# A change to a kernel

A Trainium2 kernel in Tile. Each change is traced through the code before it is run; then its result is given, and at the end why.

## The inputs

From the reference program:

~~~python
D_MODEL = 2048
BATCH = 1
SEQ = 512
DEPTH = 2
HEAD_DIM = 128
RET_HEADS = 6
RET_W = RET_HEADS * HEAD_DIM
RET_CHUNK = 128
DIFF_HEADS = 4
DIFF_QK = HEAD_DIM // 2
DIFF_W = DIFF_HEADS * HEAD_DIM
Q_BLOCK = 128
LRU_W = 768
LRU_BLOCKS = 8
LRU_BW = LRU_W // LRU_BLOCKS
CONV_W = 4
LRU_C = 8.0
D_MIX = RET_W + DIFF_W + LRU_W
SPLIT_SIZES = (RET_W, RET_W, RET_W, RET_W,
               DIFF_W, DIFF_W, DIFF_W, DIFF_W,
               LRU_W, LRU_W)
D_IN = sum(SPLIT_SIZES)
ROPE_THETA = 10000.0
EPS = 1e-6
kernel_name = "hybrid_retention_diffattn_rglru_block"
_drawn_inputs = setup_inputs
def setup_inputs(seed: int = 0) -> dict:
    key = jax.random.key(seed)
    ks = jax.random.split(key, 20)
    f32 = jnp.float32
    x = jax.random.normal(ks[0], (BATCH, SEQ, D_MODEL), f32)
    positions = jnp.broadcast_to(jnp.arange(SEQ, dtype=jnp.int32), (BATCH, SEQ))
    pre_norm_g = 1.0 + 0.05 * jax.random.normal(ks[1], (DEPTH, D_MODEL), f32)
    w_in = jax.random.normal(ks[2], (DEPTH, D_MODEL, D_IN), f32) * (D_MODEL ** -0.5)
    diff_lambda_q1 = 0.1 * jax.random.normal(ks[3], (DEPTH, DIFF_QK), f32)
    diff_lambda_k1 = 0.1 * jax.random.normal(ks[4], (DEPTH, DIFF_QK), f32)
    diff_lambda_q2 = 0.1 * jax.random.normal(ks[5], (DEPTH, DIFF_QK), f32)
    diff_lambda_k2 = 0.1 * jax.random.normal(ks[6], (DEPTH, DIFF_QK), f32)
    diff_subln_g = 1.0 + 0.05 * jax.random.normal(ks[7], (DEPTH, HEAD_DIM), f32)
    lru_conv_w = jax.random.normal(ks[8], (DEPTH, CONV_W, LRU_W), f32) * (CONV_W ** -0.5)
    lru_conv_b = 0.01 * jax.random.normal(ks[9], (DEPTH, LRU_W), f32)
    lru_wa = jax.random.normal(ks[10], (DEPTH, LRU_BLOCKS, LRU_BW, LRU_BW), f32) * (LRU_BW ** -0.5)
    lru_ba = 0.01 * jax.random.normal(ks[11], (DEPTH, LRU_W), f32)
    lru_wx = jax.random.normal(ks[12], (DEPTH, LRU_BLOCKS, LRU_BW, LRU_BW), f32) * (LRU_BW ** -0.5)
    lru_bx = 0.01 * jax.random.normal(ks[13], (DEPTH, LRU_W), f32)
    u = jax.random.uniform(ks[14], (DEPTH, LRU_W), f32, minval=0.9, maxval=0.999)
    s = u ** (1.0 / LRU_C)
    lru_lambda = jnp.log(s) - jnp.log1p(-s)
    w_out = jax.random.normal(ks[15], (DEPTH, D_MIX, D_MODEL), f32) * (D_MIX ** -0.5)
    post_norm_g = 1.0 + 0.05 * jax.random.normal(ks[16], (DEPTH, D_MODEL), f32)
    return {"x": x, "positions": positions, "pre_norm_g": pre_norm_g, "w_in": w_in,
            "diff_lambda_q1": diff_lambda_q1, "diff_lambda_k1": diff_lambda_k1,
            "diff_lambda_q2": diff_lambda_q2, "diff_lambda_k2": diff_lambda_k2,
            "diff_subln_g": diff_subln_g, "lru_conv_w": lru_conv_w, "lru_conv_b": lru_conv_b,
            "lru_wa": lru_wa, "lru_ba": lru_ba, "lru_wx": lru_wx, "lru_bx": lru_bx,
            "lru_lambda": lru_lambda, "w_out": w_out, "post_norm_g": post_norm_g}
def setup_inputs(seed=0):
    import zlib
    import numpy as np
    out = dict(_drawn_inputs(seed))
    spreads = {}
    factors = {'lru_ba': 49.682, 'lru_bx': 29.224}
    for name, (base, spread) in spreads.items():
        noise = np.random.default_rng([zlib.crc32(name.encode()), seed]).standard_normal(out[name].shape)
        drawn = base * np.exp(spread * noise) if base else spread * noise
        out[name] = __import__('jax').numpy.asarray(drawn.astype(out[name].dtype))
    for name, factor in factors.items():
        out[name] = (out[name] * factor).astype(out[name].dtype)
    return out
~~~

## The kernel

This version passes the check below. Parts that the changes do not touch are left out, as marked.

~~~python
import math
from collections import deque
from itertools import chain
from contextlib import ExitStack
from fractions import Fraction
import numpy as np
import concourse.bass as bass
import concourse.tile as tile
from concourse import mybir
from concourse._compat import with_exitstack
F32 = mybir.dt.float32
F32R = mybir.dt.float32r
# ... lines 13 to 16 left out
AX = mybir.AxisListType
PSUM = bass.MemoryType.PSUM
DRAM = bass.MemoryType.DRAM
P = 128
DM = 2048
S = 512
DEPTH = 2
NK = DM // P
NT = S // P
D_MIX = 2048
RET_H = 6
DIFF_H = 4
LRU_W = 768
# ... lines 30 to 44 stand in the diff
_INV_RET = [
    1065353216, 1063071321, 1061099790, 1059396409, 1057924709, 1056341746, 1054144565, 1052246229,
    1050606087, 1049189025, 1047353397, 1045237791, 1043409929, 1041830679, 1040466226, 1038387316,
# ... lines 48 to 60 left out
def _pieces(scale, bits, count):
    rest = Fraction(62831853071795864769252867665590057683943387987502, 10 ** 49) * scale
    unit = Fraction(2) ** int(rest).bit_length()
    out = []
    for _ in range(count):
        unit /= 2 ** bits
        q = rest // unit * unit
        rest -= q
# ... lines 69 to 77 stand in the diff
    V, A, G, T = nc.vector, nc.scalar, nc.gpsimd, nc.tensor
    ctx.enter_context(tc.manual_schedule(engines={mybir.EngineType.SP}))
    const = ctx.enter_context(tc.tile_pool(name="const", bufs=1))
    up = ctx.enter_context(tc.tile_pool(name="up", bufs=NU))
    wp = ctx.enter_context(tc.tile_pool(name="wp", bufs=WBUFS))
    tp = ctx.enter_context(tc.tile_pool(name="tp", bufs=8))
    pb = ctx.enter_context(tc.tile_pool(name="pb", bufs=4, space=PSUM))
    pm = ctx.enter_context(tc.tile_pool(name="pm", bufs=3, space=PSUM))
    pa = ctx.enter_context(tc.tile_pool(name="pa", bufs=1, space=PSUM))
    dp = ctx.enter_context(tc.tile_pool(name="dp", bufs=1, space=DRAM))
    uid = [0]
    def nm(s):
        uid[0] += 1
        return f"{s}_{uid[0]}"
    def U(s, dt=F32):
        return up.tile([P, S], dt, tag="u", name=nm(s))
    def tiny(s, n):
        t = tp.tile([P, 32], F32, tag="tiny", name=nm(s))
        return t[:, :n]
    def SM(s):
        return pm.tile([P, S], F32, tag="sm", name=nm(s))
# ... lines 99 to 104 stand in the diff
    mret = cmt[:, CM_RET:CM_RET + P]
    pp = []
    for l in range(DEPTH):
        pp.append(const.tile([P, PP_N], F32, name=f"pp{l}"))
    nc.scalar.dma_start(pp[0], ppar[0])
    mhalf = const.tile([P, 8], F32, name="mhalf")
    G.memset(mhalf, -0.5)
# ... lines 112 to 139 stand in the diff
        for _ in range(n):
            for g in list(side)[:1]:
                try:
                    next(g)
                except StopIteration:
                    side.remove(g)
# ... lines 146 to 192 stand in the diff
    sin_d = const.tile([P, S], F32, name="sin_d")
    magic = 12582912.0
    def tables():
        pi_ = U("posi", I32)
        nc.sync.dma_start(pi_, pos.rearrange("b s -> (b s)").partition_broadcast(P))
        nc.sync.dma_start(cpt, cp)
        nc.sync.dma_start(pp[1], ppar[1])
# ... lines 200 to 255 left out
    ssy = const.tile([P, NT, 4], F32, name="ssy")
    msy = const.tile([P, NT], F32, name="msy")
    rstd = const.tile([P, NT], F32, name="rstd")
    junk = const.tile([P, S], F32, name="junk")
    lamneg = const.tile([P, DEPTH], F32, name="lamneg")
    lruc = const.tile([P, DEPTH, LRU_T], F32, name="lruc")
    subg = const.tile([P, DEPTH], F32, name="subg")
# ... lines 263 to 266 left out
    def layer_params(l):
        lam_init = 0.8 - 0.6 * math.exp(-0.3 * l)
        lq = U("lq")
        nc.sync.dma_start(lq[:, :256], lamqk[l].partition_broadcast(P))
        d = tiny("dots", 2)
        for j in range(2):
            V.tensor_tensor(lq[:, 256 + 64 * j:320 + 64 * j], lq[:, 128 * j:128 * j + 64],
                            lq[:, 128 * j + 64:128 * j + 128], op=ALU.mult)
            V.tensor_reduce(d[:, j:j + 1], lq[:, 256 + 64 * j:320 + 64 * j], op=ALU.add, axis=AX.X)
        yield
        two = tiny("two", 8)
        V.memset(two, 2.0)
        log2e = 1.4426950408889634
        V.tensor_scalar(d, d, log2e, None, op0=ALU.mult)
        e = tiny("e", 2)
        G.tensor_tensor(e, two[:, :2], d, op=ALU.pow)
        yield
        V.tensor_tensor(lamneg[:, l:l + 1], e[:, 1:2], e[:, 0:1], op=ALU.subtract)
        V.tensor_scalar(lamneg[:, l:l + 1], lamneg[:, l:l + 1], -lam_init, None, op0=ALU.add)
        V.tensor_scalar(subg[:, l:l + 1], pp[l][:, PP_SUB:PP_SUB + 1], 1.0 - lam_init, None, op0=ALU.mult)
        lam = pp[l][:, PP_LAM:PP_LAM + LRU_T]
        na = tiny("na", LRU_T)
        V.tensor_scalar(na, lam, -1.0, None, op0=ALU.mult)
        V.tensor_tensor(na, na, lam, op=ALU.min)
        V.tensor_scalar(na, na, log2e, None, op0=ALU.mult)
        u = tiny("u", LRU_T)
        G.tensor_tensor(u, two[:, :LRU_T], na, op=ALU.pow)
        yield
        den = tiny("den", LRU_T)
        V.tensor_scalar(den, u, 2.0, None, op0=ALU.add)
        V.reciprocal(den, den)
        V.tensor_tensor(u, u, den, op=ALU.mult)
        s2 = tiny("s2", LRU_T)
        V.tensor_tensor(s2, u, u, op=ALU.mult)
        acc = tiny("acc", LRU_T)
        V.tensor_scalar(acc, s2, 1.0 / 19, 1.0 / 17, op0=ALU.mult, op1=ALU.add)
        for n in (15, 13, 11, 9, 7, 5, 3, 1):
            V.tensor_tensor(acc, acc, s2, op=ALU.mult)
            V.tensor_scalar(acc, acc, 1.0 / n, None, op0=ALU.add)
        V.tensor_tensor(acc, acc, u, op=ALU.mult)
        mn = tiny("mn", LRU_T)
        V.tensor_scalar(mn, lam, 0.0, None, op0=ALU.min)
        V.scalar_tensor_tensor(acc, acc, -2.0, mn, op0=ALU.mult, op1=ALU.add)
        V.tensor_scalar(lruc[:, l, :], acc, 8.0, None, op0=ALU.mult)
        yield
    def layer_rstd(st):
        ss = tiny("ss", NT)
        V.tensor_reduce(ss, ssx, op=ALU.add, axis=AX.X)
        rsqrt_mean(rstd, ss, DM, NT)
        yield
        ps = SM("rsb")
        for tb in range(NT):
# ... lines 319 to 325 left out
    def lead(n):
        for _ in range(n):
            yield
    def ready():
        prepared[0] = True
        yield
# ... lines 332 to 334 left out
    def rope(st, raw, dst, key, kind):
        yield from wait_ready()
# ... lines 337 to 345 left out
        (G if kind == 'ret' else V).tensor_tensor(raw, raw, t2, op=ALU.add)
# ... lines 347 to 351 left out
    def stack(st, nat, h, kind):
        lo_, hi_ = slice(0, 64), slice(64, 128)
# ... lines 354 to 372 left out
    def evac_rope(st, ps, dst, key, kind):
        raw = U("qk")
        V.tensor_tensor(raw, ps, st["rsb"], op=ALU.mult)
        side.append(rope(st, raw, dst, key, kind))
    def diff_attention(l, st):
        dv = st["dv"]
        st["dod"] = {}
        units = [(i, h) for i in range(NT) for h in range(DIFF_H)]
        s0s, s1s, wts, accs, pws = {}, {}, {}, {}, {}
        def stage_a(i, h):
# ... lines 383 to 401 left out
            for c, sums in ((0, s0s[i]), (1, s1s[i])):
                p = U("pr")
                A.activation(p[:, :n], sc[c][:, :n], AF.Exp, bias=mx[:, c:c + 1], scale=0.125,
                             accum_out=sums[:, h:h + 1])
# ... lines 406 to 411 left out
        def stage_b(i, h):
# ... lines 413 to 417 left out
            wt = U("wT")
            A.copy(wt[:, :n], ps[:, :n])
            wts[i, h] = wt
        def stage_c(i, h):
            if h == 0:
                accs[i] = pa.tile([P, S], F32, tag="acc", name=nm("acc"))
            wt = wts.pop((i, h))
# ... lines 425 to 427 left out
            if h == DIFF_H - 1:
# ... lines 429 to 432 left out
                ss = tiny("dss", 4)
# ... lines 434 to 444 left out
        for n in range(len(units) + 2):
            if n < len(units):
                stage_a(*units[n])
            if 0 <= n - 1 < len(units):
                stage_b(*units[n - 1])
            if 0 <= n - 2 < len(units):
                stage_c(*units[n - 2])
# ... lines 452 to 463 stand in the diff
        return s
    def evac_dg(st):
        def f(tb, ps):
            s = silu_gate(ps, tb, S, "dgs")
            V.scalar_tensor_tensor(s, ps, rstd[:, tb:tb + 1], s, op0=ALU.mult, op1=ALU.mult)
            st["dg"][tb] = s
        return f
    def diff_final(l, st):
        for tb in range(NT):
            V.tensor_tensor(st["dod"][tb], st["dod"][tb], st["dg"][tb], op=ALU.mult)
        yield
        for h in range(DIFF_H):
# ... lines 476 to 485 stand in the diff
        wts = []
        for g in range(2):
            raw, hi, lo = U("gwr"), U("gwh", F32R), U("gwl", F32R)
            nw = 4 * BW
            nc.sync.dma_start(raw[:BW, :nw], gw[l, hf, g])
            A.copy(hi[:BW, :nw], raw[:BW, :nw])
            V.tensor_tensor(lo[:BW, :nw], raw[:BW, :nw], hi[:BW, :nw], op=ALU.subtract)
            wts.append((hi, lo))
# ... lines 494 to 496 left out
        for j in range(3):
            t = 3 * hf + j
            lx = st["lx"][t]
# ... lines 500 to 508 left out
            lo = U("xl", F32R)
# ... lines 510 to 515 left out
        for g in range(2):
            wh, wl = wts[g]
            for b in range(4):
                ps = SM("gate")
                cols = slice(b * BW, (b + 1) * BW)
# ... lines 521 to 554 left out
    def evac_lx(st, ps, t):
        o = U("lx")
        V.tensor_tensor(o, ps, st["rsb"], op=ALU.mult)
        st["lx"][t] = o
    def evac_lg(st, ps, t):
        o = U("lg")
        V.tensor_tensor(o, ps, st["rsb"], op=ALU.mult)
        s = U("lgs")
# ... lines 563 to 579 stand in the diff
                     start=True, stop=True)
        pk = SM("rk")
        for n in range(NT - 1):
            T.transpose(pk[:, n * P:(n + 1) * P], k[:, n * P:(n + 1) * P], ident)
        sT = U("sT")
        V.scalar_tensor_tensor(sT.rearrange("p (n i) -> p n i", n=NT), ps.rearrange("p (n i) -> p n i", n=NT),
                               cpt[:, CP_KW + h:CP_KW + h + 1], mret[:, None, :].to_broadcast([P, NT, P]),
                               op0=ALU.mult, op1=ALU.mult)
        kn = U("kn")
        A.activation(kn[:, :384], pk[:, :384], AF.Identity, scale=cpt[:, CP_KD + h:CP_KD + h + 1])
# ... lines 590 to 609 left out
        A.activation(sq, po, AF.Square)
        ss = tiny("rss", 4)
        V.tensor_reduce(ss, sq.rearrange("p (n e) -> p n e", n=NT), op=ALU.add, axis=AX.X)
        V.tensor_scalar(ss, ss, cpt[:, CP_G2 + h:CP_G2 + h + 1], EPS, op0=ALU.mult, op1=ALU.add)
        f = tiny("rf", 4)
        G.tensor_tensor(f, ss, mhalf[:, :4], op=ALU.pow)
        V.tensor_scalar(f, f, cpt[:, CP_G1 + h:CP_G1 + h + 1], None, op0=ALU.mult)
        o = U("ro")
# ... lines 618 to 661 stand in the diff
            for n in range(4):
                t = U("xr")
                nc.sync.dma_start(t, src[tb * P:(tb + 1) * P, n * S:(n + 1) * S])
                st["xr"][tb, n] = t
                if n % 2:
                    yield
    def squares(st, tbs):
        for t in tbs:
            for q in range(4):
# ... lines 671 to 700 stand in the diff
        rs, y, xr = st["ry"][tb], st["y"][tb, n], st["xr"].pop((tb, n))
        if last and n == 3:
            A.activation(y, y, AF.Identity, scale=rs)
            G.tensor_tensor(y, y, xr, op=ALU.add)
        else:
            V.scalar_tensor_tensor(y, y, rs, xr, op0=ALU.mult, op1=ALU.add)
# ... lines 707 to 746 stand in the diff
                i = base + b
                if i < 6:
                    evac_lx(st, ps, i)
                else:
# ... lines 751 to 784 stand in the diff
        xts[k] = U("xT")
        nc.sync.dma_start(xts[k], xt[k * P:(k + 1) * P, :])
    def start_h(k):
        hi, lo = U("hhi", F32R), U("hlo", F32R)
        g = pp[0][:, PP_G + k:PP_G + k + 1]
# ... lines 790 to 795 stand in the diff
        for k in range(NK):
            j = int(k % NPOOL == 1)
            sq = U("xsq")
            A.activation(sq, xts[k], AF.Square)
            if j in acc:
                (V, G)[j].tensor_tensor(acc[j], acc[j], sq, op=ALU.add)
            else:
                acc[j] = sq
            if k % 2:
                yield
        ps = SM("ssx")
        for tb in range(NT):
            for j in range(2):
                T.matmul(ps[:, tb:tb + 1], lhsT=acc[j][:, tb * P:(tb + 1) * P], rhs=ones,
                         start=(j == 0), stop=(j == 1))
        V.tensor_copy(ssx[:, :, 0], ps[:, :NT])
        V.memset(ssx[:, :, 1:], 0.0)
        yield from layer_rstd(st)
# ... lines 814 to 816 left out
    for n in range(NWARM):
        T.matmul(wps, lhsT=warm[:, :P], rhs=warm, start=(n == 0), stop=(n == NWARM - 1))
    V.tensor_copy(junk[:, :1], wps[:, :1])
    for k in range(NK):
        if k % 2 == 0 and k // 2 in XLEAD:
            ensure(XLEAD[k // 2])
        if k > 1:
            load_xt(k)
        start_h(k)
# ... lines 826 to 844 stand in the diff
    f32 = np.float32
    idx = np.arange(P, dtype=np.float64)
    lg = np.log1p(-np.power(2.0, -5.0 - np.arange(RET_H)))
    cp = np.zeros((P, CP_N), f32)
    cp[:64, CP_INV] = np.array(_INV_RET, np.uint32).view(f32)
    cp[64:96, CP_INV] = np.array(_INV_DIFF, np.uint32).view(f32)
    cp[96:128, CP_INV] = np.array(_INV_DIFF, np.uint32).view(f32)
    cp[:, CP_SGN] = np.where(np.arange(P) >= 96, -1.0, 1.0)
# ... lines 853 to 863 left out
def _lru_order():
    order = []
    for hf in range(2):
# ... lines 867 to 870 left out
def _param_block(inp, lru):
    f32 = np.float32
    pp = np.zeros((DEPTH, P, PP_N), f32)
# ... lines 874 to 876 left out
    for col, name in ((PP_CB, "lru_conv_b"), (PP_BA, "lru_ba"), (PP_BX, "lru_bx"), (PP_LAM, "lru_lambda")):
        v = np.asarray(inp[name])[:, lru]
        pp[:, :, col:col + LRU_T] = v.reshape(DEPTH, LRU_T, P).transpose(0, 2, 1)
    pp[:, :, PP_SUB] = np.asarray(inp["diff_subln_g"])
    for g, name in enumerate(("lru_ba", "lru_bx")):
        for hf in range(2):
            pp[:, :BW, PP_SB + 2 * g + hf] = np.asarray(inp[name])[:, (4 * hf + 3) * BW:(4 * hf + 4) * BW]
    return pp
def _gate_blocks(inp):
# ... lines 886 to 891 stand in the diff
    return w.transpose(0, 4, 1, 3, 2, 5).reshape(d, c // S, r // (2 * P), P, 2 * S)
def kernel(**inputs):
    import concourse.bacc as _bacc
    from concourse.bass_utils import run_bass_kernel_spmd as _run
    cp, cm = _constants()
# ... lines 897 to 904 stand in the diff
        "in_xt": x[0].T,
        "in_pos": np.asarray(inputs["positions"]),
        "in_ppar": _param_block(inputs, lru),
        "in_lamqk": lam,
        "in_w_in": _chunks(w_in[:, :, cols]),
        "in_gw": _gate_blocks(inputs),
        "in_w_out": _chunks(w_out[:, rows, :]),
        "in_postg": np.asarray(inputs["post_norm_g"]),
# ... lines 913 to 917 left out
    args = [nc.dram_tensor(k, v.shape, mybir.dt.from_np(v.dtype), kind="ExternalInput").ap()
            for k, v in arrays.items()]
    args.append(nc.dram_tensor("out_0", (1, S, DM), F32, kind="ExternalOutput").ap())
# ... lines 921 to 924 left out
~~~

## The check

Each version is built for the chip and then run in the instruction-level simulator with its race detector on. The run must end, and the outputs must be finite and agree with the reference within bounds. A version can fail by a data race, a semaphore race, a deadlock, NaN or inf, wrong values, a read of memory that it has not written, or a refusal by the build. The simulator fills memory that was never written with NaN and refuses most reads of bytes that still belong to an earlier tile. Tile gives a tile its slot at its first write; tiles of one tag take their slots in the order in which the code first writes them, while other ready work may be reordered; a deadlock over slots is found when the kernel is built.

## Change 1, to the kernel above

~~~diff
--- before.py
+++ after.py
@@ -30,15 +30,16 @@
 LRU_T = LRU_W // P
 BW = 96
 EPS = 1e-6
-NU = 77
+NU = 75
 WBUFS = 3
+RBUFS = 4
 NWARM = 9
 NPOOL = 4
 LEAD, SLEAD, RLEAD = 4, 8, 6
-DEFER = 3
 HP = 300
 XLEAD = {0: 0, 1: 1, 2: 2, 4: 3, 5: 4, 6: 5}
-C_RQ, C_RV, C_RG, C_DQ, C_DK, C_DV, C_DG, C_LX = 0, 1536, 2304, 3072, 3584, 4096, 4608, 5120
+(G_DV, G_V, G_G, G_VG, G_DQ, G_DK, G_LX, G_LX1, G_LX2, G_R0, G_R1, G_R2, G_DG) = range(13)
+K_LRU, K_RET, K_DIFF = (0, 1, 8, 9, 2, 3), (10, 11, 4, 5, 12, 13), (6, 7, 14, 15)
 PP_G, PP_CW, PP_CB, PP_BA, PP_BX, PP_LAM, PP_SUB, PP_SB, PP_N = 0, 16, 40, 46, 52, 58, 64, 65, 69
 CP_INV, CP_SGN, CP_KW, CP_KD, CP_G1, CP_G2, CP_N = 0, 1, 2, 8, 14, 20, 26
 CM_ID, CM_RET, CM_DIFF, CM_N = 0, 128, 256, 768
@@ -69,9 +70,17 @@
         out.append(float(q))
     return out
 class Pass:
-    def __init__(self, form, wsrc, kts, banks, act, evac, defer=False):
-        self.form, self.wsrc, self.kts = form, wsrc, kts
-        self.banks, self.act, self.evac, self.defer = banks, act, evac, defer
+    def __init__(self, form, wsrc, act, evac):
+        self.form, self.wsrc, self.act, self.evac = form, wsrc, act, evac
+class Pair:
+    def __init__(self, w1, w2, act, sums, out1, out2):
+        self.w, self.act, self.sums, self.out = (w1, w2), act, sums, (out1, out2)
+        self.x, self.b22 = {}, {}
+A11_B11, A12_B21, S1_T1, S2_T2, S4_B22, S3_T3, A22_T4 = range(7)
+SUM_OF = {S1_T1: 0, S2_T2: 1, S4_B22: 3, S3_T3: 2}
+UNITS = ([(A11_B11, c) for c in range(4)] + [(A12_B21, c) for c in range(4)] + [(S1_T1, c) for c in range(4)]
+         + [(s, c) for c in range(4) for s in (S2_T2, S4_B22)]
+         + [(S3_T3, c) for c in range(4)] + [(A22_T4, c) for c in range(4)])
 @with_exitstack
 def tile_hybrid_trunk(ctx, tc, x, xt, pos, ppar, lamqk, w_in, gw, w_out, postg, cp, cm, out):
     nc = tc.nc
@@ -99,6 +108,9 @@
     x2 = x.rearrange("b s d -> (b s) d")
     out2 = out.rearrange("b s d -> (b s) d")
     xs = dp.tile([S, DM], F32, name="xs")
+    sums_in = [dp.tile([4, 4, 2, P, S], F32R, name=f"sums_in{l}") for l in range(DEPTH)]
+    sums_out = [dp.tile([4, 4, 2, P, S], F32R, name=f"sums_out{l}") for l in range(DEPTH)]
+    vg = [dp.tile([S, 3 * S], F32, name=f"vg{l}") for l in range(DEPTH)]
     cmt = const.tile([P, CM_N], F32, name="cmt")
     cpt = const.tile([P, CP_N], F32, name="cpt")
     ident = cmt[:, CM_ID:CM_ID + P]
@@ -112,28 +124,73 @@
     ones = const.tile([P, 1], F32, name="ones")
     G.memset(ones, 1.0)
     A.activation(ones, ones, AF.Identity)
-    passes = []
-    chunk_list = []
-    chunk_tiles = {}
+    units = []
+    unit_tiles = {}
     loaded = [0]
     last_copy = [None]
-    def load_chunk(i):
-        p, c = chunk_list[i]
-        raw = wp.tile([P, 2, S], F32, tag="raw", name=nm("raw"))
-        hi = wp.tile([P, 2, S], F32R, tag="whi", name=nm("whi"))
-        lo = wp.tile([P, 2, S], F32R, tag="wlo", name=nm("wlo"))
-        src = p.wsrc[c].rearrange("p (k c) -> p k c", k=2)
-        for a, b in (((0, 1), (1, 2)) if i == 0 else ((0, 2),)):
-            if i == 0:
-                load_xt(a)
-            nc.sync.dma_start(raw[:, a:b, :], src[:, a:b, :])
-            last_copy[0] = A.copy(hi[:, a:b, :], raw[:, a:b, :])
-            V.tensor_tensor(lo[:, a:b, :], raw[:, a:b, :], hi[:, a:b, :], op=ALU.subtract)
-        chunk_tiles[i] = (hi, lo)
+    def load_raw(src):
+        raw = wp.tile([P, 2, S], F32, tag="raw", name=nm("raw"), bufs=RBUFS)
+        nc.sync.dma_start(raw, src.rearrange("p (k c) -> p k c", k=2))
+        return raw
+    def split_tiles():
+        return (wp.tile([P, 2, S], F32R, tag="whi", name=nm("whi")),
+                wp.tile([P, 2, S], F32R, tag="wlo", name=nm("wlo")))
+    def split(hi, lo, raw):
+        last_copy[0] = A.copy(hi, raw)
+        V.tensor_tensor(lo, raw, hi, op=ALU.subtract)
+    def load_first(p):
+        src = p.wsrc[0].rearrange("p (k c) -> p k c", k=2)
+        raw = wp.tile([P, 2, S], F32, tag="raw", name=nm("raw"), bufs=RBUFS)
+        hi, lo = split_tiles()
+        for a in range(2):
+            load_xt(a)
+            nc.sync.dma_start(raw[:, a:a + 1, :], src[:, a:a + 1, :])
+            split(hi[:, a:a + 1, :], lo[:, a:a + 1, :], raw[:, a:a + 1, :])
+        return hi, lo
+    def load_pair_unit(p, s, c):
+        w1, w2 = p.w
+        sums = None
+        if s in SUM_OF:
+            sums = U("sh", F32R), U("sl", F32R)
+            assert (SUM_OF[s], c) in p.sums.written
+            for part in range(2):
+                nc.sync.dma_start(sums[part], p.sums.dram[SUM_OF[s], c, part])
+        hi, lo = split_tiles()
+        if s in (A11_B11, S1_T1, S2_T2, A22_T4):
+            if s == A11_B11:
+                p.x[c] = [U("wx"), U("wx")]
+                for kk in range(2):
+                    nc.sync.dma_start(p.x[c][kk], w1[c][:, kk * S:(kk + 1) * S])
+            else:
+                raw = load_raw(w2[c] if s == S1_T1 else w2[c + 4] if s == S2_T2 else w1[c + 4])
+                if s == S2_T2:
+                    p.b22[c] = raw
+                for kk in range(2):
+                    G.tensor_tensor(p.x[c][kk], p.x[c][kk], raw[:, kk, :], op=ALU.add)
+            for kk in range(2):
+                split(hi[:, kk, :], lo[:, kk, :], p.x[c][kk])
+            if s == A22_T4:
+                del p.x[c]
+        elif s == S3_T3:
+            raw, more = load_raw(w2[c]), load_raw(w2[c + 4])
+            G.tensor_tensor(raw, raw, more, op=ALU.add)
+            split(hi, lo, raw)
+        else:
+            split(hi, lo, p.b22.pop(c) if s == S4_B22 else load_raw(w1[c + 4]))
+        return hi, lo, sums
     def ensure(i):
-        while loaded[0] <= min(i, len(chunk_list) - 1):
+        while loaded[0] <= min(i, len(units) - 1):
+            n = loaded[0]
+            p, u = units[n]
             with tc.high_priority(HP):
-                load_chunk(loaded[0])
+                if isinstance(p, Pair):
+                    unit_tiles[n] = load_pair_unit(p, *u)
+                elif n == 0:
+                    unit_tiles[n] = load_first(p)
+                else:
+                    hi, lo = split_tiles()
+                    split(hi, lo, load_raw(p.wsrc[u]))
+                    unit_tiles[n] = hi, lo
             loaded[0] += 1
     side = deque()
     def pump(n=1):
@@ -146,47 +203,133 @@
     def drain():
         while side:
             pump()
-    cbase = [0]
+    ubase = [0]
     def run_pass(p):
-        nb = len(p.banks)
-        ps = {b: pb.tile([P, S], F32, tag="big", name=nm("big")) for b in p.banks}
-        nch = len(p.kts) // 2
-        base = cbase[0]
-        cbase[0] += nch
-        cnt = {b: 0 for b in p.banks}
-        total = len(p.kts) * 3
+        ps = {b: pb.tile([P, S], F32, tag="big", name=nm("big")) for b in range(4)}
+        base = ubase[0]
+        ubase[0] += 8
         def mm(c, b):
-            hi, lo = chunk_tiles[base + c]
+            hi, lo = unit_tiles[base + c]
             for kk in range(2):
-                ah, al = p.act[p.kts[2 * c + kk]]
-                for wt, at in ((hi, ah), (hi, al), (lo, ah)):
+                ah, al = p.act[2 * c + kk]
+                for n, (wt, at) in enumerate(((hi, ah), (hi, al), (lo, ah))):
                     if p.form == "A":
                         lhsT, rhs = wt[:, kk, b * P:(b + 1) * P], at
                     else:
                         lhsT, rhs = at[:, b * P:(b + 1) * P], wt[:, kk, :]
-                    T.matmul(ps[b], lhsT=lhsT, rhs=rhs, start=(cnt[b] == 0), stop=(cnt[b] == total - 1))
-                    cnt[b] += 1
-            if cnt[b] == total:
+                    T.matmul(ps[b], lhsT=lhsT, rhs=rhs, start=(c == kk == n == 0), stop=(c == 7 and kk == 1 and n == 2))
+            if c == 7:
                 with tc.high_priority(HP):
                     p.evac(b, ps[b])
-        order = []
-        rest = 0
-        if p.defer:
-            order += [(c, b) for c in range(DEFER) for b in p.banks[:2]]
-            order += [(c, b) for b in p.banks[2:] for c in range(DEFER)]
-            rest = DEFER
-        tail = nch - (2 if nb == 4 else 3)
-        for c in range(rest, tail):
-            order += [(c, b) for b in p.banks]
-        for b in p.banks:
-            order += [(c, b) for c in range(tail, nch)]
+        order = [(c, b) for c in range(6) for b in range(4)]
+        order += [(c, b) for b in range(4) for c in (6, 7)]
         for n, (c, b) in enumerate(order):
-            ensure(base + max(c, n // nb) + 2)
+            ensure(base + max(c, n // 4) + 2)
             mm(c, b)
             if n % 2 == 1:
                 pump()
-        for c in range(nch):
-            del chunk_tiles[base + c]
+        for c in range(8):
+            del unit_tiles[base + c]
+    def run_pair(p):
+        base = ubase[0]
+        ubase[0] += len(UNITS)
+        ps, c1, c5 = {}, {}, {}
+        lo_, hi_ = slice(0, 256), slice(256, 512)
+        def stationary(s, c, kk, part, sums):
+            if s in SUM_OF:
+                return sums[part][:, kk * 256:(kk + 1) * 256]
+            k = 2 * c + kk + (0 if s == A11_B11 else 8)
+            return p.act[k][part][:, hi_ if s == A22_T4 else lo_]
+        def evac(s, t, x):
+            o1, o2 = p.out
+            if s == A11_B11:
+                c1[t] = U("c1")
+                A.copy(c1[t], x)
+            elif s == A12_B21:
+                e = U("e")
+                V.tensor_tensor(e, x, c1[t], op=ALU.add)
+                o1(t, e)
+            elif s == S1_T1:
+                c5[t] = U("c5")
+                A.copy(c5[t], x)
+            elif s == S2_T2:
+                V.tensor_tensor(c1[t], x, c1[t], op=ALU.subtract)
+                V.tensor_tensor(c5[t], c5[t], c1[t], op=ALU.add)
+            elif s == S4_B22:
+                e = U("e")
+                V.tensor_tensor(e, x, c5[t], op=ALU.add)
+                o2(t, e)
+            elif s == S3_T3:
+                V.tensor_tensor(c5[t], c5[t], x, op=ALU.subtract)
+                V.tensor_tensor(c1[t], x, c1[t], op=ALU.subtract)
+                o2(2 + t, c5.pop(t))
+            else:
+                V.tensor_tensor(c1[t], x, c1[t], op=ALU.add)
+                o1(2 + t, c1.pop(t))
+        for n, (s, c) in enumerate(UNITS):
+            ensure(base + n + 3)
+            hi, lo, sums = unit_tiles.pop(base + n)
+            for t in range(2):
+                if c == 0:
+                    ps[s, t] = pb.tile([P, S], F32, tag="big", name=nm("big"))
+                for kk in range(2):
+                    ah, al = (stationary(s, c, kk, part, sums)[:, t * P:(t + 1) * P] for part in range(2))
+                    for m, (wt, at) in enumerate(((hi, ah), (hi, al), (lo, ah))):
+                        T.matmul(ps[s, t], lhsT=at, rhs=wt[:, kk, :], start=(c == kk == m == 0),
+                                 stop=(c == 3 and kk == 1 and m == 2))
+                if c == 3:
+                    with tc.high_priority(HP):
+                        evac(s, t, ps.pop((s, t)))
+            pump(2)
+    class Sums:
+        def __init__(self, dram, f):
+            self.dram, self.f, self.made, self.written = dram, f, {}, set()
+        def make(self, c, n, eng):
+            f, made = self.f, self.made
+            t = made[c, n] = U("sf")
+            def minus(dst, a, b):
+                if isinstance(a, tuple):
+                    eng.tensor_tensor(dst, a[0], b, op=ALU.subtract)
+                    eng.tensor_tensor(dst, dst, a[1], op=ALU.add)
+                else:
+                    eng.tensor_tensor(dst, a, b, op=ALU.subtract)
+            for kk in range(2):
+                cols = slice(kk * 256, (kk + 1) * 256)
+                (a11, a21), (a12, a22) = f[2 * c + kk], f[2 * c + kk + 8]
+                if n == 0:
+                    minus(t[:, cols], a21, a22)
+                elif n == 1:
+                    minus(t[:, cols], a11, made[c, 0][:, cols])
+                elif n == 2:
+                    minus(t[:, cols], a11, a21)
+                else:
+                    minus(t[:, cols], a12, made[c, 1][:, cols])
+            hi, lo = U("sfh", F32R), U("sfl", F32R)
+            A.copy(hi, t)
+            eng.tensor_tensor(lo, t, hi, op=ALU.subtract)
+            for part, x in enumerate((hi, lo)):
+                nc.gpsimd.dma_start(self.dram[n, c, part], x)
+            self.written.add((n, c))
+            if n == 3:
+                del made[c, 0], made[c, 1], made[c, 3]
+            if n == 2:
+                del made[c, 2]
+                for k in (2 * c, 2 * c + 1, 2 * c + 8, 2 * c + 9):
+                    del f[k]
+        def rest(self, eng):
+            for c in range(4):
+                for n in (1, 3):
+                    self.make(c, n, eng)
+                    yield
+            for c in range(4):
+                self.make(c, 2, eng)
+                yield
+        def chunk(self, c, eng):
+            for n in (0, 1, 3, 2):
+                self.make(c, n, eng)
+                yield
+    def halves(x):
+        return x[:, :256], x[:, 256:]
     cos_r = const.tile([P, S], F32, name="cos_r")
     sin_r = const.tile([P, S], F32, name="sin_r")
     cos_d = const.tile([P, S], F32, name="cos_d")
@@ -452,12 +595,34 @@
             yield
             if units[min(n, 15)][0] >= 2:
                 yield
-    def evac_dv(st):
-        def f(tb, ps):
-            t = U("dv")
-            A.activation(t, ps, AF.Identity, scale=rstd[:, tb:tb + 1])
-            st["dv"][tb] = t
+    def out_dv(st):
+        def f(tb, e):
+            def task():
+                A.activation(e, e, AF.Identity, scale=rstd[:, tb:tb + 1])
+                st["dv"][tb] = e
+                yield
+            side.append(task())
         return f
+    def out_vg(l, block, gate0):
+        def f(tb, e):
+            def task():
+                r = rstd[:, tb:tb + 1]
+                if gate0:
+                    V.tensor_scalar(e[:, :gate0], e[:, :gate0], r, None, op0=ALU.mult)
+                if gate0 < S:
+                    s = U("rgs")
+                    A.activation(s[:, gate0:], e[:, gate0:], AF.Sigmoid, scale=r)
+                    V.scalar_tensor_tensor(e[:, gate0:], e[:, gate0:], r, s[:, gate0:], op0=ALU.mult, op1=ALU.mult)
+                nc.gpsimd.dma_start(vg[l][tb * P:(tb + 1) * P, block * S:(block + 1) * S], e)
+                yield
+            side.append(task())
+        return f
+    def load_vg(l, h, gate):
+        t = U("rvg")
+        col = (gate * S + h * P) if h < 4 else 2 * S + gate * 256 + (h - 4) * P
+        nc.sync.dma_start(t.rearrange("p (n e) -> p n e", n=NT),
+                          vg[l].rearrange("(n p) c -> p n c", p=P)[:, :, col:col + P])
+        return t
     def silu_gate(ps, tb, width, name):
         s = U(name)
         A.activation(s[:, :width], ps, AF.Sigmoid, scale=rstd[:, tb:tb + 1])
@@ -476,10 +641,9 @@
             ps = SM("dT")
             for tb in range(NT):
                 T.transpose(ps[:, tb * P:(tb + 1) * P], st["dod"][tb][:, h * P:(h + 1) * P], ident)
-            hi, lo = U("mhi", F32R), U("mlo", F32R)
-            A.activation(hi, ps, AF.Identity, scale=subg[:, l:l + 1])
-            V.scalar_tensor_tensor(lo, ps, subg[:, l:l + 1], hi, op0=ALU.mult, op1=ALU.subtract)
-            st["mix"][6 + h] = (hi, lo)
+            m = U("mf")
+            A.activation(m, ps, AF.Identity, scale=subg[:, l:l + 1])
+            mixed(l, st, K_DIFF[h], m)
             yield
     def lru_half(l, st, hf):
         pr = pp[l]
@@ -563,17 +727,16 @@
         A.activation(s, o, AF.Sigmoid)
         G.tensor_tensor(s, s, o, op=ALU.mult)
         st["lg"][t] = s
-    def lru_final(st):
+    def lru_final(l, st):
         for t in range(LRU_T):
             m = st["lh"][t]
             V.tensor_tensor(m, m, st["lg"][t], op=ALU.mult)
-            hi, lo = U("mhi", F32R), U("mlo", F32R)
-            A.copy(hi, m)
-            V.tensor_tensor(lo, m, hi, op=ALU.subtract)
-            st["mix"][10 + t] = (hi, lo)
+            mixed(l, st, K_LRU[t], m)
             yield
     def ret_head(l, st, h):
-        q, k, v = st["rq"][h], st["rk"][h], st["rv"][h]
+        v = load_vg(l, h, 0)
+        yield
+        q, k = st["rq"][h], st["rk"][h]
         ps = SM("rs")
         for n in range(NT):
             T.matmul(ps[:, n * P:(n + 1) * P], lhsT=k[:, n * P:(n + 1) * P], rhs=q[:, n * P:(n + 1) * P],
@@ -618,44 +781,33 @@
         V.tensor_tensor(o.rearrange("p (n e) -> p n e", n=NT), po.rearrange("p (n e) -> p n e", n=NT),
                         f[:, :, None].to_broadcast([P, NT, P]), op=ALU.mult)
         st["ro"][h] = o
-        del st["rq"][h], st["rk"][h], st["rv"][h]
+        del st["rq"][h], st["rk"][h]
         yield
     def ret_all(l, st, heads):
         for h in heads:
             yield from ret_head(l, st, h)
-    def ret_final(st, heads):
+    def ret_final(l, st, heads):
         for h in heads:
+            g = load_vg(l, h, 1)
+            yield
             o = st["ro"].pop(h)
-            G.tensor_tensor(o, o, st["rg"][h], op=ALU.mult)
+            G.tensor_tensor(o, o, g, op=ALU.mult)
             ps = SM("rT")
             for tb in range(NT):
                 T.transpose(ps[:, tb * P:(tb + 1) * P], o[:, tb * P:(tb + 1) * P], ident)
-            hi, lo = U("mhi", F32R), U("mlo", F32R)
-            A.copy(hi, ps)
-            V.tensor_tensor(lo, ps, hi, op=ALU.subtract)
-            st["mix"][h] = (hi, lo)
+            m = U("mf")
+            A.copy(m, ps)
+            mixed(l, st, K_RET[h], m)
             yield
-    def evac_rvg(st, items):
-        def f(tb, ps):
-            gl = [j for j, (kind, h) in enumerate(items) if kind == "g"]
-            if gl:
-                g0, g1 = gl[0] * P, (gl[-1] + 1) * P
-                s = silu_gate(ps[:, g0:g1], tb, g1 - g0, "rgs")
-            for j, (kind, h) in enumerate(items):
-                d = st["rv" if kind == "v" else "rg"]
-                if h not in d:
-                    d[h] = U("r" + kind)
-                dst = d[h][:, tb * P:(tb + 1) * P]
-                src = ps[:, j * P:(j + 1) * P]
-                if kind == "v":
-                    if j % 2:
-                        A.activation(dst, src, AF.Identity, scale=rstd[:, tb:tb + 1])
-                    else:
-                        V.tensor_scalar(dst, src, rstd[:, tb:tb + 1], None, op0=ALU.mult)
-                else:
-                    V.scalar_tensor_tensor(dst, src, rstd[:, tb:tb + 1], s[:, j * P - g0:(j + 1) * P - g0],
-                                           op0=ALU.mult, op1=ALU.mult)
-        return f
+    def mixed(l, st, k, m):
+        hi, lo = U("mhi", F32R), U("mlo", F32R)
+        A.copy(hi, m)
+        V.tensor_tensor(lo, m, hi, op=ALU.subtract)
+        st["mix"][k] = (hi, lo)
+        st["mf"][k] = halves(m)
+        c = k % 8 // 2
+        if all(n in st["mf"] for n in (2 * c, 2 * c + 1, 2 * c + 8, 2 * c + 9)):
+            side.appendleft(st["sums_out"].chunk(c, G))
     def load_x(l, st):
         src = x2 if l == 0 else xs
         for tb in range(NT):
@@ -671,30 +823,36 @@
                 A.activation(junk, st["y"][t, q], AF.Square, accum_out=ssx[:, t, q:q + 1])
                 if q % 2:
                     yield
-    def evac_y(l, st, n):
-        def f(tb, ps):
-            y = U("y")
-            A.activation(junk, ps, AF.Square, accum_out=ssy[:, tb, n:n + 1])
+    def out_y(l, st, n):
+        def f(tb, y):
+            A.activation(junk, y, AF.Square, accum_out=ssy[:, tb, n:n + 1])
             st["y"][tb, n] = y
-            if n == 3:
+            here = [m for m in range(4) if (tb, m) in st["y"]]
+            if len(here) == 4:
                 ms = tiny("sy", 1)
-                V.scalar_tensor_tensor(ms, ssy[:, tb, 3:4], 1.0 / DM, msy[:, tb:tb + 1], op0=ALU.mult, op1=ALU.add)
+                V.scalar_tensor_tensor(ms, ssy[:, tb, n:n + 1], 1.0 / DM, msy[:, tb:tb + 1], op0=ALU.mult, op1=ALU.add)
                 st["ry"][tb] = tiny("ry", 1)
                 G.tensor_tensor(st["ry"][tb], ms, mhalf[:, :1], op=ALU.pow)
-            V.tensor_tensor(y, ps, st["pg"][n], op=ALU.mult)
-            if n == 2:
+            V.tensor_tensor(y, y, st["pg"][n], op=ALU.mult)
+            if len(here) == 3:
                 ss = tiny("sy", 1)
-                V.tensor_reduce(ss, ssy[:, tb, :3], op=ALU.add, axis=AX.X)
+                V.tensor_tensor(ss, ssy[:, tb, 0:1], ssy[:, tb, 1:2], op=ALU.add)
+                V.tensor_tensor(ss, ss, ssy[:, tb, n:n + 1], op=ALU.add)
                 V.tensor_scalar(msy[:, tb:tb + 1], ss, 1.0 / DM, EPS, op0=ALU.mult, op1=ALU.add)
-            if n == 3 and l == DEPTH - 1:
+            if len(here) == 4 and l == DEPTH - 1:
                 for q in range(4):
                     finish(l, st, tb, q)
-            elif n == 3:
-                if tb % 2:
-                    for q in range(4):
-                        for t in (tb - 1, tb):
-                            finish(l, st, t, q)
-                    side.append(squares(st, (tb - 1, tb)))
+            elif len(here) == 4 and tb % 2:
+                for q in (0, 2, 1, 3):
+                    for t in (tb - 1, tb):
+                        finish(l, st, t, q)
+                    turn(l, st, tb // 2, q)
+                if tb == 3:
+                    nx = st["next"]["sums_in"]
+                    for c in range(4):
+                        nx.make(c, 0, V)
+                    side.append(nx.rest(G))
+                side.append(squares(st, (tb - 1, tb)))
         return f
     def finish(l, st, tb, n):
         last = l == DEPTH - 1
@@ -707,40 +865,48 @@
         dst = out2 if last else xs
         eng = nc.sync if last and tb >= 2 else nc.gpsimd
         eng.dma_start(dst[tb * P:(tb + 1) * P, n * S:(n + 1) * S], y)
-        if not last:
-            hn = st["next"]["h"]
+    def turn(l, st, half, n):
+        hn, fn = st["next"]["h"], st["next"]["f"]
+        cols = slice(half * 256, half * 256 + 256)
+        for jj in range(2):
             ps = SM("hT")
-            for j in range(4):
-                T.transpose(ps[:, j * P:(j + 1) * P], y[:, j * P:(j + 1) * P], ident)
-            for j in range(4):
-                k = 4 * n + j
+            for j in range(2):
+                for i in range(2):
+                    y = st["y"][2 * half + i, n]
+                    T.transpose(ps[:, j * 256 + i * P:j * 256 + (i + 1) * P],
+                                y[:, (2 * jj + j) * P:(2 * jj + j + 1) * P], ident)
+            fb = U("hf") if half else None
+            for j in range(2):
+                k = 4 * n + 2 * jj + j
                 if k not in hn:
                     hn[k] = (U("hhi", F32R), U("hlo", F32R))
-                hi, lo = (t[:, tb * P:(tb + 1) * P] for t in hn[k])
+                hi, lo = (t[:, cols] for t in hn[k])
                 g = pp[l + 1][:, PP_G + k:PP_G + k + 1]
-                A.activation(hi, ps[:, j * P:(j + 1) * P], AF.Identity, scale=g)
-                V.scalar_tensor_tensor(lo, ps[:, j * P:(j + 1) * P], g, hi, op0=ALU.mult, op1=ALU.subtract)
+                src = ps[:, j * 256:(j + 1) * 256]
+                if half:
+                    f = fb[:, j * 256:(j + 1) * 256]
+                    A.activation(f, src, AF.Identity, scale=g)
+                    fn[k] = (tuple(t[:, :256].bitcast(F32) for t in hn[k]), f)
+                A.activation(hi, src, AF.Identity, scale=g)
+                V.scalar_tensor_tensor(lo, src, g, hi, op0=ALU.mult, op1=ALU.subtract)
     def new_state():
         return {k: {} for k in ("h", "dq", "dk", "dqs", "dks", "dv", "dg", "lx", "lg", "lh", "rq", "rk", "rv", "rg", "ro",
-                                "mix", "y", "ry", "xr", "pg")}
+                                "mix", "y", "ry", "xr", "pg", "f", "mf")}
     states = [new_state() for _ in range(DEPTH)]
+    for l in range(DEPTH):
+        states[l]["sums_in"] = Sums(sums_in[l], states[l]["f"])
+        states[l]["sums_out"] = Sums(sums_out[l], states[l]["mf"])
     for l in range(DEPTH - 1):
         states[l]["next"] = states[l + 1]
-    allk = list(range(NK))
-    outk = list(range(10, 16)) + list(range(0, 10))
     layer_passes = []
     for l in range(DEPTH):
         st = states[l]
         W = w_in[l]
-        tbs = list(range(NT))
-        def A_(c0, evac):
-            return Pass("A", W[c0 // S], allk, tbs, st["h"], evac)
-        def B_(c0, evac, defer=False):
-            return Pass("B", W[c0 // S], allk, tbs, st["h"], evac, defer)
-        def ev_rq(st, base):
+        def A_(g, evac):
+            return Pass("A", W[g], st["h"], evac)
+        def ev_r(st, p):
             def f(b, ps):
-                i = base + b
-                evac_rope(st, ps, st["rq"] if i < 6 else st["rk"], i % 6, "ret")
+                evac_rope(st, ps, st["rk"] if b % 2 else st["rq"], 2 * p + b // 2, "ret")
             return f
         def ev_l(st, base):
             def f(b, ps):
@@ -751,34 +917,30 @@
                     evac_lg(st, ps, i - 6)
             return f
         seq = [
-            (B_(C_DV, evac_dv(st), l > 0), []),
-            (A_(C_DQ, lambda b, ps, st=st: evac_rope(st, ps, st["dq"], b, "dq")), []),
-            (A_(C_DK, lambda b, ps, st=st: evac_rope(st, ps, st["dk"], b, "dk")),
+            (A_(G_DQ, lambda b, ps, st=st: evac_rope(st, ps, st["dq"], b, "dq")), []),
+            (Pair(W[G_DV], W[G_V], st["h"], st["sums_in"], out_dv(st), out_vg(l, 0, S)), []),
+            (Pair(W[G_G], W[G_VG], st["h"], st["sums_in"], out_vg(l, 1, 0), out_vg(l, 2, 256)), []),
+            (A_(G_DK, lambda b, ps, st=st: evac_rope(st, ps, st["dk"], b, "dk")),
              [lambda st=st, l=l: diff_attention(l, st)]),
-            (A_(C_LX, ev_l(st, 0)), [lambda st=st, l=l: lru_half(l, st, 0)]),
-            (A_(C_LX + 512, ev_l(st, 4)), [lambda st=st, l=l: lru_half(l, st, 1)]),
-            (A_(C_LX + 1024, ev_l(st, 8)), [lambda st=st: lru_final(st)]),
-            (A_(C_RQ, ev_rq(st, 0)), []),
-            (A_(C_RQ + 512, ev_rq(st, 4)), []),
-            (A_(C_RQ + 1024, ev_rq(st, 8)), []),
-            (B_(C_RV, evac_rvg(st, [("v", 0), ("v", 1), ("v", 2), ("v", 3)])),
-             [lambda st=st, l=l: ret_all(l, st, range(4))]),
-            (B_(C_RV + 512, evac_rvg(st, [("v", 4), ("v", 5), ("g", 0), ("g", 1)])),
-             [lambda st=st, l=l: ret_all(l, st, (4, 5))]),
-            (B_(C_RV + 1024, evac_rvg(st, [("g", 2), ("g", 3), ("g", 4), ("g", 5)])),
-             [lambda st=st: ret_final(st, range(6))]),
-            (B_(C_DG, evac_dg(st)), [lambda st=st, l=l: diff_final(l, st)]),
+            (A_(G_LX, ev_l(st, 0)), [lambda st=st, l=l: lru_half(l, st, 0)]),
+            (A_(G_LX1, ev_l(st, 4)), [lambda st=st, l=l: lru_half(l, st, 1)]),
+            (A_(G_LX2, ev_l(st, 8)), [lambda st=st, l=l: lru_final(l, st)]),
+            (A_(G_R0, ev_r(st, 0)), [lambda st=st, l=l: ret_all(l, st, (0, 1))]),
+            (A_(G_R1, ev_r(st, 1)), [lambda st=st, l=l: ret_all(l, st, (2, 3)),
+                                     lambda st=st, l=l: ret_final(l, st, (0, 1))]),
+            (A_(G_R2, ev_r(st, 2)), [lambda st=st, l=l: ret_all(l, st, (4, 5)),
+                                     lambda st=st, l=l: ret_final(l, st, range(2, 6))]),
+            (Pass("B", W[G_DG], st["h"], evac_dg(st)), [lambda st=st, l=l: diff_final(l, st)]),
         ]
+        if l:
+            seq[0:3] = seq[1:3] + seq[0:1]
         WO = w_out[l]
-        for n in range(4):
-            groups = [tbs] if n < 3 else [[0, 1], [2, 3]]
-            for g in groups:
-                seq.append((Pass("B", WO[n], outk, g, st["mix"], evac_y(l, st, n)), []))
+        for n in (0, 2):
+            seq.append((Pair(WO[n], WO[n + 1], st["mix"], st["sums_out"], out_y(l, st, n), out_y(l, st, n + 1)), []))
         layer_passes.append(seq)
         for p, _ in seq:
-            passes.append(p)
-            for c in range(len(p.kts) // 2):
-                chunk_list.append((p, c))
+            for u in (UNITS if isinstance(p, Pair) else range(8)):
+                units.append((p, u))
     st = states[0]
     xts = {}
     def load_xt(k):
@@ -790,6 +952,14 @@
         A.activation(hi, xts[k], AF.Identity, scale=g)
         V.scalar_tensor_tensor(lo, xts[k], g, hi, op0=ALU.mult, op1=ALU.subtract)
         st["h"][k] = (hi, lo)
+    def start_sums():
+        for c in range(4):
+            for k in (2 * c, 2 * c + 1, 2 * c + 8, 2 * c + 9):
+                G.tensor_scalar(xts[k], xts[k], pp[0][:, PP_G + k:PP_G + k + 1], None, op0=ALU.mult)
+                st["f"][k] = halves(xts.pop(k))
+            st["sums_in"].make(c, 0, G)
+            yield
+        yield from st["sums_in"].rest(G)
     def start_norm():
         nc.sync.dma_start(cmt, cm)
         acc = {}
@@ -826,19 +996,18 @@
     for l in range(DEPTH):
         st = states[l]
         if l == 0:
-            side.append(chain(start_norm(), lead(LEAD), tables(), layer_params(0), layer_params(1), ready()))
+            side.append(chain(start_norm(), start_sums(), tables(), layer_params(0), layer_params(1), ready()))
         else:
             side.append(chain(lead(RLEAD), layer_rstd(st)))
         for i, (p, tasks) in enumerate(layer_passes[l]):
-            if i == 13:
+            if i >= 11:
                 drain()
-            if i in (13, 14, 15, 16):
-                n = i - 13
-                st["pg"][n] = U("pg")
-                nc.sync.dma_start(st["pg"][n], postg[l, n * S:(n + 1) * S].partition_broadcast(P))
-            if i == 15:
+                for n in (2 * i - 22, 2 * i - 21):
+                    st["pg"][n] = U("pg")
+                    nc.sync.dma_start(st["pg"][n], postg[l, n * S:(n + 1) * S].partition_broadcast(P))
+            if i == 12:
                 side.append(load_x(l, st))
-            run_pass(p)
+            (run_pair if isinstance(p, Pair) else run_pass)(p)
             for t in tasks:
                 side.append(t())
 def _constants():
@@ -886,6 +1055,19 @@
     w = np.stack([np.asarray(inp["lru_wa"]), np.asarray(inp["lru_wx"])], axis=1)
     w = w.reshape(DEPTH, 2, 2, 4, BW, BW)
     return w.transpose(0, 2, 1, 4, 3, 5).reshape(DEPTH, 2, 2, BW, 4 * BW)
+def _columns(lru):
+    rq, rk, rv, rg, dq, dk, dv, dg, lx, lg = np.split(
+        np.arange(6656), np.cumsum([768, 768, 768, 768, 512, 512, 512, 512, 768]))
+    head = [(rq[h * P:(h + 1) * P], rk[h * P:(h + 1) * P]) for h in range(RET_H)]
+    return np.concatenate([dv, rv[:S], rg[:S], rv[S:], rg[S:], dq, dk, lx[lru], lg[lru],
+                           *[x for qk in head for x in qk], dg])
+def _rows(lru):
+    tiles = {}
+    for t, k in enumerate(K_LRU):
+        tiles[k] = D_MIX - LRU_W + lru[t * P:(t + 1) * P]
+    for h, k in enumerate(K_RET + K_DIFF):
+        tiles[k] = np.arange(h * P, (h + 1) * P)
+    return np.concatenate([tiles[k] for k in range(NK)])
 def _chunks(w):
     d, r, c = w.shape
     w = w.reshape(d, r // (2 * P), 2, P, c // S, S)
@@ -897,8 +1079,7 @@
     lru = _lru_order()
     x = np.asarray(inputs["x"])
     w_in, w_out = np.asarray(inputs["w_in"]), np.asarray(inputs["w_out"])
-    cols = np.concatenate([np.arange(C_LX), C_LX + lru, C_LX + LRU_W + lru])
-    rows = np.concatenate([D_MIX - LRU_W + lru, np.arange(D_MIX - LRU_W)])
+    cols, rows = _columns(lru), _rows(lru)
     lam = np.concatenate([np.asarray(inputs[f"diff_lambda_{n}"]) for n in ("q1", "k1", "q2", "k2")], axis=1)
     arrays = {
         "in_x": x,
~~~

### Trace

**Step 1. The hunks in order.**
- Constants: `NU` 77 to 75, new `RBUFS = 4`, column groups `G_*`, mix orders `K_*`.
- `Pair` and `UNITS`: a seven-product block multiplication of 28 units.
- New DRAM tiles: `sums_in` and `sums_out` (F32R, [4,4,2,128,512]) and `vg` (F32, [512,1536]).
- Loaders: `load_raw`, `split`, `load_first`, `load_pair_unit`, with tags `raw`, `whi`, `wlo`, `u`.
- `run_pass` simplified. `run_pair` uses `pb` tag `big`. `Sums` makes the activation combinations and stores them to DRAM.
- `out_dv`, `out_vg`, `load_vg`: retention v and gate go through DRAM.
- `mixed`, `out_y`, `turn`: new evacuation, layer turn and norm bookkeeping.
- Pass list, `start_sums`, driver indices 11 and 12, host `_columns` and `_rows`.

**Step 2. Space.** `u` loses 2 × 2048 = 4096 B per partition. `raw` goes from 3 to 4 buffers of 2 × 512 × 4 = 4096 B, a gain of 4096 B. The SBUF sum is unchanged. PSUM pools stay at 4 + 3 + 1 = 8 banks.

**Step 3. Is the algebra right?** The units give T1 = B11+B12, T2 = T1+B22, T4 = T2+B21, T3 = B12+B22. `make` gives S1 = A21−A22, S2 = A11−S1, S3 = A11−A21, S4 = A12−S2.
- `o1(t)`: A11·B11 + A12·B21, which is C11.
- After S2_T2, c1 = S2T2 − A11B11 and c5 = S1T1 + c1 = A11B12 + S2B22. Adding S4B22 gives A11B12 + A12B22, which is C12.
- c5 − S3T3 = A21B12 + A22B22, which is C22.
- S3T3 − c1 + A22T4 = A21B11 + A22B21, which is C21.

The signs agree, and `SUM_OF` maps S4 to 3 and S3 to 2, as `make` numbers them.

**Step 4. Slices and PSUM groups.** `sums[part][:, kk*256:(kk+1)*256]` followed by `t*P` gives 128 stationary columns, matching the layout of `make`. For c = 0, kk = 0, m = 0 `start` is true; for c = 3, kk = 1, m = 2 `stop` is true. Each (s, t) has its own bank. At S2/S4 for alternating c, four banks are open together, and `pb` has four. The preceding S1 banks are evacuated at c = 3, so they can be returned.

**Step 5. Is `assert (SUM_OF[s], c) in p.sums.written` met?** In layer 0 pass 0 gives 16 pumps. `start_norm` takes 8 yields plus those of `layer_rstd`, whose tail is left out. With about ten in all, (0,0) is made near pump 11 and (1,0) near 15. The pair loads S1 c=0 (index 8) at n = 5, after 10 more pumps, 26 in all. S2 c=0 (index 12) is loaded at n = 9, after 34. S3 c=0 (index 20) is loaded at n = 17, after 50, while (2,0) is made near 23. The margin is wide. In layer 1 `nx.make(c, 0, V)` runs at `tb == 3`, and `rest` heads the queue. For the output pairs `drain()` at `i >= 11` finishes every `chunk`. Pass 10 prefetches at most two units ahead, which are A11_B11 and need no sums. The assertion holds.

**Step 6. Reads of `vg`.** `out_vg` tasks enter `side` before the `ret_all` tasks, and the queue is served from its front, so the stores are traced first. Head 4's gate is at 2·512 + 256 = 1280, which is where `_columns` puts `rg[S:]` inside block 2. Head 0's v is at column 0. The tiles come from a tile pool, so the store-to-load dependency is tracked.

**Step 7. New operands: the reload of the sums.** The destination is `sums = U("sh", F32R), U("sl", F32R)`, and the transfer is `nc.sync.dma_start(sums[part], p.sums.dram[SUM_OF[s], c, part])`. The DRAM source is `dp.tile([4, 4, 2, P, S], F32R, ...)`. Question: is a plain HWDGE copy legal here, since both sides carry one dtype? The Trainium skill, in its DMA page on bandwidth and descriptors, says that a float32r source is read as float32, so a transfer with a float32r destination always counts as a cast. It says that a cast during DMA belongs to SWDGE (GpSimd) only, and that this is enforced at build time. The issuing queue is `nc.sync`, which is HWDGE. Equal dtypes therefore do not close the question; the rule names exactly this case.

The neighbours confirm how the other lines stand. `nc.gpsimd.dma_start(self.dram[n, c, part], x)` also has an F32R destination but runs on SWDGE, where a cast is allowed. The old weight path loads by DMA into F32 `raw` and rounds with `A.copy(hi, raw)`, and `load_raw` with `split` still does. The gate weights use `raw` in F32 as well. `wx` tiles and `load_vg` are F32 to F32. Among the printed lines only the sums reload sends an HWDGE transfer into F32R.

No bitcast to F32 stands on either side of that line, unlike `t[:, :256].bitcast(F32)` in `turn`. It is traced without condition: the first pair reaches S1_T1 c = 0 at n = 5.

**Step 8. Remaining places.**
- `p.b22[c]` is held from S2 to the adjacent S4, and S3 takes two `raw` tiles; four buffers cover both.
- The GpSimd operations in `make`, `start_sums` and the weight additions touch SBUF only. `out_y` reads SBUF tiles.
- `msy` is written when three blocks are present and read when four are.
- `turn` reads both bitcast halves before `del f[k]`; these views alias live tiles that Tile tracks.
- A slot cycle in `u` with 75 buffers and in-order SP cannot be totalled, as many users of the tag are left out.

**Step 9. Weighing.** The arithmetic, indexing and task order hold. The certain fault on the printed lines is the SP-issued DMA into an F32R tile, a cast that HWDGE cannot do, met while the kernel is being built, before any slot scheduling or simulation. The remaining doubt is whether the builder treats an F32R-to-F32R copy as a plain one. The forecast is a refusal by the build at the first `nc.sync.dma_start(sums[part], ...)`.

Verdict before the run: the build refuses it (chance of passing: 22 in 100).

### Result

The version was refused by the build.

~~~text
ValueError: only gpsimd can initiate dmas that cast (dtypes that differ, or float32r to float32r), but attempted to cast in_=AP(tensor=Tile(name='sums_in0_81', shape=VecI64([4, 4, 2, 128, 512]), dtype=dt.float32r, base_partition=0, manual_sbuf_range=None, manual_base_name=None, donated_from=None), offset=0, ap=[[512, 128], [1, 512]], const_val=None, runtime_checks=(), dep_tracking_offset=None) to out=AP(tensor=Tile(name='sh_189_843', shape=VecI64([128, 512]), dtype=dt.float32r, base_partition=0, manual_sbuf_range=None, manual_base_name=None, donated_from=None), offset=0, ap=[[512, 128], [1, 512]], const_val=None, runtime_checks=(), dep_tracking_offset=None)
  line 1010, in tile_hybrid_trunk: (run_pair if isinstance(p, Pair) else run_pass)(p)
  line 270, in run_pair: ensure(base + n + 3)
  line 187, in ensure: unit_tiles[n] = load_pair_unit(p, *u)
  line 157, in load_pair_unit: nc.sync.dma_start(sums[part], p.sums.dram[SUM_OF[s], c, part])
~~~

## Trying a fix

Step 7 found this fault: the message's `sums_in0_81` and `sh_189_843` are the float32r source and destination of the reload on `nc.sync`. With float32r on both sides, the load must be issued from `nc.gpsimd`, as the matching store already is; no other printed HWDGE transfer has float32r on it.

~~~diff
--- before.py
+++ after.py
@@ -155,5 +155,5 @@
             assert (SUM_OF[s], c) in p.sums.written
             for part in range(2):
-                nc.sync.dma_start(sums[part], p.sums.dram[SUM_OF[s], c, part])
+                nc.gpsimd.dma_start(sums[part], p.sums.dram[SUM_OF[s], c, part])
         hi, lo = split_tiles()
         if s in (A11_B11, S1_T1, S2_T2, A22_T4):
~~~

GpSimd may issue a float32r to float32r transfer, and the values were already rounded by `make`, so they come back unchanged. No tile or byte is added. The reload leaves the in-order SP stream and joins the GpSimd work, where it waits for its store and for two `u` slots. The main risk is a slot deadlock among the 75 buffers, or another fault that the early refusal hid, since many users of the tag are left out. Chance of passing: 69 in 100.

The patched version passed the check.

The pass confirms that issuing the reload from `nc.gpsimd` satisfies the build, and that the patched version shows no deadlock, race or wrong value in this check; the patched version was not run on a chip. The patch cures the fault for the check. It gives up the reload's place in the SP stream. Giving both sides of this line as float32 with `bitcast(F32)` would keep it on `nc.sync`.

## Why change 1 failed

The deciding rule comes from the message, and the Trainium skill's DMA page agrees: only GpSimd may start a DMA that casts, and a copy from float32r to float32r counts as a cast, because the float32r source is read as float32. Before the change the weights arrived by DMA in the `F32` tile `raw`, and `A.copy` rounded them into `F32R` afterwards, so no such transfer left SP.

On a chip. The build refuses this version, so no program exists and nothing reaches a chip.

The trace in hindsight. The forecast was right. Step 7 decided it: it set the `nc.sync` reload with two `F32R` sides against the rule on float32r, and saw that the `nc.gpsimd` store is allowed. Its count also holds: index 8 is loaded at n = 5.

Step 8 is false in "`turn` reads both bitcast halves before `del f[k]`": `turn` only records those views in `fn[k]`; they are read in `make`, through `minus`, before `make` itself deletes `f[k]`.

Step 5's "about ten in all" rested on the left-out end of `layer_rstd`.

The result settles step 9's doubt whether a float32r copy counts as plain: it does not. Step 8's doubt about a slot cycle in `u` is settled for the patched version, which passed with 75 buffers and the reload on GpSimd; the failing version never got that far.

To carry over. When a change adds a DMA with a float32r tile at its destination, check which engine issues it: equal dtypes do not make it a plain copy, so issue it from GpSimd, as the repair does.
